# A change to a kernel

A Trainium2 kernel in raw Bass. Each change is traced through the code before it is run; then its result is given, and at the end why.

## The inputs

From the reference program:

~~~python
D_MODEL = 1024
BATCH = 1
SEQ = 1024
DEPTH = 2
GRID_W = 64
CTX_LEN = 256
F32 = jnp.float32
ALPHA = (2.0 * DEPTH) ** 0.25
BETA = (8.0 * DEPTH) ** -0.25
LN_EPS = 1e-5
NORM_EPS = 1e-6
NEG = -1e30
GLA_HEADS = 4
GLA_DK = 64
GLA_DV = 128
GLA_RANK = 16
GLA_TAU = 16.0
GLA_CHUNK = 64
NA_HEADS = 8
NA_DH = 64
NA_KH = 8
NA_KW = 16
ML_HEADS = 4
ML_DQK = 64
ML_DV = 128
ML_CHUNK = 64
SW_HEADS = 8
SW_KV_HEADS = 2
SW_DH = 64
SW_WINDOW = 128
SW_BLOCK = 128
ROPE_BASE = 10000.0
GLA_W = GLA_HEADS * GLA_DV
NA_W = NA_HEADS * NA_DH
ML_W = ML_HEADS * ML_DV
SW_W = SW_HEADS * SW_DH
EVEN_SPLITS = (GLA_HEADS * GLA_DK, GLA_HEADS * GLA_DK, GLA_W, GLA_W, 2 * GLA_RANK, NA_W, NA_W, NA_W, NA_W)
ODD_SPLITS = (ML_HEADS * ML_DQK, ML_HEADS * ML_DQK, ML_W, ML_W, 4 * ML_HEADS, SW_W, SW_KV_HEADS * SW_DH, SW_KV_HEADS * SW_DH, SW_W)
EVEN_IN = sum(EVEN_SPLITS)
ODD_IN = sum(ODD_SPLITS)
EVEN_OUT = GLA_W + NA_W
ODD_OUT = ML_W + SW_W
N_EVEN = (DEPTH + 1) // 2
N_ODD = DEPTH // 2
def setup_inputs(seed: int = 0) -> dict:
    key = jax.random.key(seed)
    ks = jax.random.split(key, 20)
    def nrm(k, shape, scale):
        return jax.random.normal(k, shape, F32) * scale
    ml_base = jnp.stack([jnp.full((ML_HEADS,), -1.0, F32), jnp.linspace(3.0, 6.0, ML_HEADS, dtype=F32)])
    return {
        'x': nrm(ks[0], (BATCH, SEQ, D_MODEL), 1.0),
        'c': nrm(ks[1], (BATCH, D_MODEL), 1.0),
        'ctx': nrm(ks[2], (BATCH, CTX_LEN, D_MODEL), 1.0),
        'c_ctx': nrm(ks[3], (D_MODEL,), 1.0),
        'w_ada': nrm(ks[4], (DEPTH, D_MODEL, 3 * D_MODEL), 0.5 * D_MODEL ** -0.5),
        'b_ada': nrm(ks[5], (DEPTH, 3 * D_MODEL), 0.02),
        'ln_g': 1.0 + nrm(ks[6], (DEPTH, D_MODEL), 0.02),
        'ln_b': nrm(ks[7], (DEPTH, D_MODEL), 0.02),
        'w_in_even': nrm(ks[8], (N_EVEN, D_MODEL, EVEN_IN), D_MODEL ** -0.5),
        'w_out_even': nrm(ks[9], (N_EVEN, EVEN_OUT, D_MODEL), BETA * EVEN_OUT ** -0.5),
        'gla_gate_w': nrm(ks[10], (N_EVEN, 2, GLA_RANK, GLA_HEADS * GLA_DK), GLA_RANK ** -0.5),
        'gla_gate_b': 2.0 + nrm(ks[11], (N_EVEN, 2, GLA_HEADS * GLA_DK), 0.1),
        'gla_norm_g': 1.0 + nrm(ks[12], (N_EVEN, GLA_W), 0.02),
        'na_rpb': nrm(ks[13], (N_EVEN, NA_HEADS, 2 * NA_KH - 1, 2 * NA_KW - 1), 0.1),
        'w_in_odd': nrm(ks[14], (N_ODD, D_MODEL, ODD_IN), D_MODEL ** -0.5),
        'w_out_odd': nrm(ks[15], (N_ODD, ODD_OUT, D_MODEL), BETA * ODD_OUT ** -0.5),
        'ml_gate_b': ml_base[None, None] + nrm(ks[16], (N_ODD, 2, 2, ML_HEADS), 0.1),
        'ml_norm_g': 1.0 + nrm(ks[17], (N_ODD, ML_W), 0.02),
        'sw_sink': nrm(ks[18], (N_ODD, SW_HEADS), 0.5),
    }
def setup_inputs(seed=0):
    import zlib
    import numpy as np
    out = dict(_drawn_inputs(seed))
    spreads = {}
    factors = {'ctx': 3.936,
     'c_ctx': 3.433,
     'b_ada': 6.716,
     'gla_gate_w': 4.282,
     'gla_gate_b': 8.0,
     'gla_norm_g': 38.57,
     'na_rpb': 64.0,
     'ml_norm_g': 60.042,
     'sw_sink': 64.0}
    for name, (base, spread) in spreads.items():
        noise = np.random.default_rng([zlib.crc32(name.encode()), seed]).standard_normal(out[name].shape)
        drawn = base * np.exp(spread * noise) if base else spread * noise
        out[name] = jnp.asarray(drawn.astype(out[name].dtype))
    for name, factor in factors.items():
        out[name] = (out[name] * factor).astype(out[name].dtype)
    return out
~~~

## The kernel

This version passes the check below. Parts that the changes do not touch are left out, as marked.

~~~python
from collections import namedtuple
from contextlib import ExitStack
import numpy as np
import concourse.bass as bass
from concourse import mybir
ALU = mybir.AluOpType
ACT = mybir.ActivationFunctionType
AX_X = mybir.AxisListType.X
F32 = mybir.dt.float32
P = 128
D = 1024
KT = D // P
LAT = 1024
CTX = 256
T = CTX + LAT
NT = T // P
CT = CTX // P
# ... lines 18 to 25 left out
DH = 64
QSCALE = DH ** -0.5
# ... lines 28 to 44 left out
VG = 8 * 3 + CT
GATE_ROWS = 64
WBUFS = 5
CHUNKS_ALL = [(0, CTX), (CTX, 512), (CTX + 512, 512)]
CHUNKS_LAT = CHUNKS_ALL[1:]
LAST = CTX + 768
TAIL_ACT = 5
FAST = (((0, 256), (512, 256)), ((CTX, 192), (CTX + 384, 192)))
NORMS = ([(0, 512), (512, 512), (LAST, 256)], [(0, 0), (CTX, 384), (CTX + 384, 384), (LAST, 256)])
# ... lines 54 to 56 left out
                  ("reset", 512), ("mask", 3 * CHUNK)):
    CONST[_name] = (_off, _w)
    _off += _w
# ... lines 60 to 66 stand in the diff
GATES_AT = 2 * LAT
GATES_SUM_AT = GATES_AT + 32 * KT
TABLES_W = GATES_SUM_AT + P
# ... lines 70 to 103 left out
N_UNITS = (len(units_even(0)), len(units_odd(0)))
def early_gate(l, f):
    return l == 1 and f >= 4
# ... lines 107 to 111 left out
def scan_order(d):
    if d == 0:
        return list(range(NT))
# ... lines 115 to 121 stand in the diff
    slots, passed = (sum(s[0] == "gap" for s in main) if marked else len(main)), 0
    units, ropes = [], []
    for s in filler:
        if s[0] in BEHIND:
            ropes.append(s)
# ... lines 127 to 138 left out
    for s in main:
# ... lines 140 to 150 left out
        while done < passed * len(units) // slots:
            out += units[done]
            done += 1
            other = other if under_way() else 0
# ... lines 155 to 192 left out
def paced(l, ci, head, centre, square, scale, following=0.8):
# ... lines 194 to 200 left out
    for t0, n in chunks:
        bank, stage = Slot(), Slot()
        out += [("mm", kind, dest, t0, n, bank, stage, part) for part in range(4)]
        if dest in ("rq", "kk") and t0 >= CTX:
# ... lines 205 to 207 left out
    items = [(h, o, w) for h in range(2) for o, w, _ in unit.chunks] + [None]
# ... lines 209 to 211 left out
def attention(l, fills, others):
    units = [(j, i) for j in range(4) for i in range(N_UNITS[l])]
    steps, n, per = [], len(units), N_UNITS[l]
    def named(x):
        j, i = units[x]
        return ("att", l, j, i), unit_of(("att", l, j, i))
    for x in range(-2, n + 1):
        step = []
        turns = [("ptrans", *named(x), g) for g in range(len(turn_groups(named(x)[1])))] if 0 <= x < n else []
        if 0 <= x < n:
            step.append(("recip", *named(x)))
        new = named(x + 2) if x + 2 < n else None
        if new:
            step += [("scores", *new), ("top", *new, 0)]
        step += turns[:2]
        if new:
            step += [("top", *new, 1), ("exp", *new)]
        step += [("gap",)] + turns[2:] + [("gap",)]
        if 0 <= x - 1 < n:
            step.append(("pv", *named(x - 1)))
        steps.append(step)
    out, at = [], 0
    for j in range(4):
        last = j == 3
        to = len(steps) if last else (j + 1) * per - l
        weave = interleave if l else alternate
        out += weave([s for step in steps[at:to] for s in step], fills[j])
        at = to
        if not last:
            to = (j + 1) * per + 3
            out += weave([s for step in steps[at:to] for s in step], others[j])
            at = to
    return [("one_bank", l, True)] + out + [("one_bank", l, False)]
def scans(l, fills):
    steps = [dict(l=l, p=p, i=i, t=(scan_order(0)[i], scan_order(1)[i]), wanted=(l == 0 or i >= CT))
             for p in range(2) for i in range(NT)]
    for q in steps:
        q["second"] = q["t"][0] in scan_order(1)[:q["i"]]
        assert q["second"] == (q["t"][1] in scan_order(0)[:q["i"]])
        q["d"] = (0, 1) if q["t"][0] < q["t"][1] else (1, 0)
        q["t"] = tuple(sorted(q["t"]))
    out, main = [], []
    for x in range(2 * NT + 3):
        if x in (NT, NT + 3):
            out += interleave(main, fills[x > NT])
            main = []
        now, one, two, three = (steps[x - y] if 0 <= x - y < 2 * NT else None for y in range(4))
        turned = three and three["second"] and three["wanted"]
        if l:
            main += [("rows_store",), ("ml_load", now)] if x == 0 else []
            main += [("lin_norm", three)] * bool(turned) + ([("ml_update", two), ("ml_past", two)] if two else [])
            main += [("ml_load", steps[x + 1])] if x + 1 < 2 * NT else []
            main += [("ml_attend", one)] * bool(one) + ([("ml_keys", now), ("ml_mask", now)] if now else [])
            main += [("ml_inside", two)] * bool(two) + [("lin_turn", three, Slot())] * bool(turned)
            main += [("lin_out", two)] * bool(two) + [("lin_square", two)] * bool(two and two["second"] and two["wanted"])
            main += [("lin_mul", now)] * bool(now) + [("gap",)]
            continue
        main += [("lin_square", three)] * bool(turned) + ([("lin_chunk", two, 0), ("lin_inside", two)] if two else [])
        main += [("lin_attend", one)] * bool(one) + [("lin_scale", now)] * bool(now) + [("lin_chunk", two, 1)] * bool(two)
        main += [("lin_keys", one)] * bool(one) + [("lin_out", two)] * bool(two) + [("gap",)]
        main += [("lin_norm", three), ("lin_turn", three, Slot())] if turned else []
        main += [("lin_mul", now)] * bool(now) + [("gap",)]
    return out + interleave(main, fills[2])
# ... lines 275 to 287 left out
def fast_projection(l, ps):
    out = []
    for g in range(KT // 2):
        first, middle, second, third = (Slot() for _ in range(4))
# ... lines 292 to 305 left out
def norm(l, ci):
    out = []
    for f in range(KT):
        out.append(("centre", l, ci, f))
    out += [("square_sum", l, ci), ("rstd", l, ci)]
    out += [("scale", l, ci, f) for f in range(KT)]
    return out if l else out + [("next", ci, f) for f in range(KT)]
# ... lines 313 to 334 stand in the diff
        out += project((group, j, w), w, chunks_q if w == "q" else CHUNKS_ALL)
    return out if group == "na" else out + values(group, j)
def between(products, extra):
    ends = [i + 1 for i, s in enumerate(products)
            if s[0] != "mm" and (i + 1 == len(products) or products[i + 1][0] == "mm")
            or s[0] == "mm" and s[7] == 3 and (i + 1 == len(products) or products[i + 1][0] == "mm")]
    out, at, used = [], 0, 0
    for n, e in enumerate(ends):
        out += products[at:e]
        at = e
# ... lines 345 to 351 left out
def cut_after(steps, n):
    at = [i for i, x in enumerate(steps) if x[0] == "pair"][n]
    return steps[:at], steps[at:]
ROW_PARTS = ((0, CTX + 512), (CTX + 512, T))
def make_schedule():
# ... lines 357 to 385 left out
    s += q[:4] + sum(([turn, x] for turn, x in zip(turns, q[4:])), []) + turns[4:]
    s += [("banks", 2)]
    k, v = project(("ml", 1, "k"), "k", CHUNKS_ALL), values("ml", 1)
    vv, kk = project(("sw", 0, "v"), "vv", CHUNKS_ALL), project(("sw", 0, "k"), "kk", CHUNKS_ALL)
    first = k[:4] + v[:8] + k[4:8] + vv[:4] + k[8:] + v[8:] + vv[4:]
# ... lines 391 to 401 stand in the diff
        at = last.index(("top", ("att", 1, j, i), unit_of(("att", 1, j, i)), 1)) + 1
        last[at:at] = x
    s += last + [("banks", 6)]
# ... lines 405 to 411 left out
    for n, st in enumerate(s):
        if st[0] == "pair":
            last_use[st[4]] = n
    for n, st in enumerate(s):
        st = list(st)
# ... lines 417 to 430 left out
        at = {"mm": 5, "ada": 3, "ada_turn": 3, "lin_turn": 2, "rows_turn": 2, "gate0": 2, "gate_sums": 2, "gates": 3, "gates_sum": 3, "fast": 5, "pair": 4}.get(st[0])
        if at is not None and st[at] is not None:
            fresh, slot = st[at] not in banks, st[at]
# ... lines 434 to 444 left out
        if st[0] in ("mm", "rope"):
            staged = st[2] == "gate" or (st[2] in ("rq", "kk") and st[3] >= CTX)
            st[6] = stages.setdefault(st[6], len(stages)) if staged else None
        if st[0] in ("gates", "gates_sum"):
# ... lines 449 to 455 stand in the diff
BANK_OF, FORMER, BANK_TURN, BEFORE_ATT = {}, {}, {0: -1, 1: -2}, {}
SCHEDULE = make_schedule()
LAST_PRODUCT = {s[1]: s for s in SCHEDULE if s[0] == "mm" and s[2] != "lr"}
FIRST = [("ada", 0, _f) for _s in SCHEDULE if _s[0] == "ada" and _s[3] is None for _f in _s[2]]
# ... lines 460 to 462 left out
               list(TILE_PAIRS[_s[1]]) if _s[0] == "tile_sum" and _s[2] == 0 else
# ... lines 464 to 466 left out
WEIGHT_AT = {k: n for n, k in enumerate(PLAN)}
# ... lines 468 to 485 left out
def readers(pair):
    if pair[0] in ("gla", "ml"):
        return [("lin_pe", pair[0] == "ml", pair[1]), ("lin_dve", pair[0] == "ml", pair[1])]
    return [("att_pe", int(pair[0] == "sw"), pair[1])]
def before(uid, n=1):
    _, l, j, i = uid
# ... lines 492 to 514 left out
    def at(self, key):
        name, value = self.known[key] if self.known is not None else ("vector_done", 1)
        return self.sems[name], value
# ... lines 518 to 524 left out
def build(nc, a, known):
    with ExitStack() as stack:
        def sb(name, shape):
            return stack.enter_context(nc.sbuf_tensor(name, shape, F32))
        def bank(name, n=1):
# ... lines 530 to 532 left out
        at, up = c.at, c.up
        hT = sb("hT", [P, KT, T])
        yT = sb("yT", [P, KT, T])
        weights = sb("weights", [P, WBUFS, KT, P])
        pair = sb("pair", [P, 2, 2 * T + VG * P])
        kvT = sb("kvT", [P, T])
        kvV = sb("kvV", [P, NT, P])
# ... lines 540 to 543 left out
        vstage = sb("vstage", [P, 2, 512])
# ... lines 545 to 553 left out
        mixed = bank("mixed", 3)
        SCB = mixed[:, 512:1536]
        turned = bank("turned", 2)
# ... lines 557 to 560 left out
        PJ = [bank("proj0"), mixed[:, 1024:1536], SC[:, 0:512], SC[:, 512:1024], MI, OV]
# ... lines 562 to 629 left out
        def lin(at, n=2):
# ... lines 631 to 699 left out
        def token_part(m, k):
            if m == 5:
                return yT[:, 2 * k:2 * k + 2, 0:HALF // 2]
            ap = tables[:, 2 * LAT + (0 if m == 6 else 4) * HALF:]
            if m == 4 and k == 2:
                ap, k = pair[:, 1, 2 * T + VG * P - HALF:], 0
            elif m == 4 and k == 3:
                ap, k = gate_w, 0
            return ap[:, k * HALF:(k + 1) * HALF].rearrange("p (h n) -> p h n", h=2)
        def halves(ap):
            return ap.rearrange("p (h n) -> p h n", h=2)
        def half_at(x):
            return slice(CTX + x * HALF, CTX + (x + 1) * HALF)
# ... lines 713 to 764 left out
        def step_before(q, first=0, by=1):
# ... lines 766 to 925 left out
        def _(pe):
# ... lines 927 to 973 left out
            def s_fast(l, ps, g, m, u):
# ... lines 975 to 978 left out
                if m == 1:
                    pe.wait_ge(*at(("tsum", l, ps)))
                    pe.wait_ge(*at(("weight", one)))
# ... lines 982 to 985 left out
                elif m == 4:
                    pe.wait_ge(*at(("weight", two)))
# ... lines 988 to 1006 left out
            def s_mm(kind, dest, t0, n, u, stage, part):
                w = WEIGHT_AT.get(kind)
                src = yT if dest == "out" else hT
                if part == 0:
                    pe.wait_ge(*at(("lr_loaded",) if dest == "lr" else ("weight", w)))
# ... lines 1012 to 1014 left out
                    if kind[:2] == ("ml", 0):
                        for ci in norms_of(t0, n):
                            pe.wait_ge(*at(("h1", ci)))
                    if dest == "out" and kind[2] == 0:
                        for f in range(KT):
                            early = early_gate(kind[1], f)
                            pe.wait_ge(*at(("y_turned", kind[1], f) if early else ("gated", kind[1], f, CHUNKS_ALL[chunk_of(t0)][0])))
# ... lines 1022 to 1036 left out
                for k in range(2 * part, 2 * part + 2):
                    if dest == "lr":
                        pe.wait_ge(*at(("modulated", k)))
                        rows = slice(32 * (k % 3), 32 * (k % 3 + 1))
# ... lines 1041 to 1062 left out
            def s_pair(g, m, part, u, stage):
                one, two = tile_of(g, 0), tile_of(g, 1)
                left = {1: one[:, 0:4], 6: sum_two, 2: one[:, 4:8], 7: two[:, 0:4], 5: sum_one, 4: two[:, 4:8], 3: one[:, 4:8]}[m]
                if part == 0:
                    if m in (1, 6, 5) or m == 7 or (m == 4 and not kept_apart(g)):
                        wait_bank(pe, u)
                    if m == 1:
                        for kind in TILE_PAIRS[g]:
                            pe.wait_ge(*at(("weight", WEIGHT_AT[kind])))
                    if m == 6:
                        pe.wait_ge(*at(("token_parts", 1, 3)))
# ... lines 1074 to 1081 stand in the diff
                    if m == 3:
                        pe.wait_ge(*at(("quarter", g, 5)))
                        pe.wait_ge(*at(("tile_sum", g, 3)))
                to = halves(PJ[BANK_OF[u]][:, 0:HALF])
# ... lines 1086 to 1095 left out
            def s_gates(t0, n, u, stage):
                pe.wait_ge(*at(("tables",)))
                for ci in norms_of(t0, n):
                    pe.wait_ge(*at(("h1", ci)))
                wait_bank(pe, u)
                for k in range(KT):
                    rows = slice(32 * (k % 4), 32 * (k % 4) + 32)
# ... lines 1103 to 1105 left out
            def s_gates_sum(t0, n, u, stage):
                pe.wait_ge(*at(("staged", stage)))
# ... lines 1108 to 1110 left out
            def s_scores(uid, unit):
                _, l, j, i = uid
                if i == 0:
                    for w in (("rq",) if l else ("q", "k")):
                        pe.wait_ge(*at(("filled", "sw" if l else "na", j, w)))
                    if l:
                        pe.wait_ge(*at(("filled", "sw", 0, "kk")))
                        pe.wait_ge(*at(("filled", "sw", 0, "vv")))
                    if j == 0:
                        pe.wait_ge(*at(("lin_dve", l, 1)))
                        pe.wait_ge(*at(("lin_act", l, 1)))
                        pe.wait_ge(*at(("proj_free", BEFORE_ATT[l])))
# ... lines 1123 to 1127 left out
                for part in ("ctx", "lat") if unit.ctx_first else ("lat", "ctx"):
                    if part == "lat" and not unit.nk:
                        continue
                    for hh in range(2):
                        rows = slice(hh * DH, (hh + 1) * DH)
# ... lines 1133 to 1142 left out
            def s_ptrans(uid, unit, g):
# ... lines 1144 to 1159 left out
            def s_pv(uid, unit):
                _, l, j, i = uid
                vals = kvV[:, :, :] if l else pg(att_slot(l, j))
                if l == 0 and i == 0:
                    pe.wait_ge(*at(("filled", "na", j, "v")))
# ... lines 1165 to 1254 left out
                        last = nc.tensor.matmul(out_of(1, h, x), buf(q, "at")[:, o:o + P], pv(lin_slot(1, p))[:, t, h, 0:VW],
                                                start=False, stop=True, skip_group_check=True)
# ... lines 1257 to 1291 left out
                            last = nc.tensor.matmul(out_of(l, h, x)[r, :], buf(q, "at")[r, o:o + CHUNK],
                                                    pv(lin_slot(l, p))[r, t, h, 0:P], start=False,
                                                    stop=False, skip_group_check=True)
                done(last, ("inside", l, p, i))
            def s_lin_chunk(q, n):
# ... lines 1297 to 1300 left out
                if n == 0 and i == 0:
                    pe.wait_ge(*at(("filled", "gla", p, "v0")))
# ... lines 1303 to 1360 left out
        def _(dve):
            V = nc.vector
            def link(ins, *keys):
                ins.then_inc(*up("vector_done", *keys))
                dve.wait_ge(*c.last("vector_done"))
            def s_setup():
# ... lines 1367 to 1373 left out
                pairs = [x.rearrange("p (k n) -> p k n", n=2) for x in (cond, rstat[:, :])]
# ... lines 1375 to 1382 left out
            def s_ada_turn(l, fs, u):
                dve.wait_ge(*at(("ada_turn", l, fs[0])))
                turned = ada_turn_bank(fs, u).rearrange("p (f n) -> p f n", n=32)[:, :, 0:2]
# ... lines 1386 to 1394 left out
            def s_modulate(k):
                dve.wait_ge(*at(("x", k)))
                for w, (t0, n) in ((1, (0, CTX)), (0, (CTX, LAT))):
                    link(V.tensor_scalar(hT[:, k, t0:t0 + n], hT[:, k, t0:t0 + n], mods[:, 0, 8 + k, w:w + 1],
                                         mods[:, 0, k, w:w + 1], ALU.mult, ALU.add),
                         *([] if w else [("modulated", k)]))
            def s_mm(kind, dest, t0, n, u, stage, part):
# ... lines 1402 to 1413 stand in the diff
                        dve.wait_ge(*at(r))
                    link(V.tensor_copy(value_tiles(kind, t0), two_tiles(u)), ("proj_free", u),
                         *([("filled", *kind)] if t0 + n == T else []))
                elif dest == "gate":
                    l, f = kind[1], kind[2]
                    e, y = vstage[:, stage % 2, 0:n], yT[:, f, t0:t0 + n]
                    if early_gate(l, f):
                        dve.wait_ge(*at(("gate_read", stage)))
                        link(V.tensor_copy(y, ps), ("proj_free", u))
                        dve.wait_ge(*at(("staged", stage)))
                        link(V.tensor_tensor(y, y, e, ALU.mult), ("gate_early", f, t0), ("stage_used", stage))
                        return
                    dve.wait_ge(*at(("y_turned", l, f)))
                    dve.wait_ge(*at(("gate_read", stage)))
                    link(V.tensor_tensor(y, y, ps, ALU.mult), ("proj_free", u))
                    dve.wait_ge(*at(("staged", stage)))
                    link(V.tensor_tensor(y, y, e, ALU.mult), ("gated", l, f, t0), ("stage_used", stage))
                elif dest == "out":
                    l, f = kind[1], kind[2]
                    i = RESID_AT[(l, f, t0)]
                    dve.wait_ge(*at(("proj", u)))
# ... lines 1435 to 1453 left out
            def s_tsum(l, ps, x):
                t0, n = FAST[l][ps]
                b11, b12, b21, b22 = (yT[:, k:k + 4, t:t + n] for k in (0, 4) for t in (t0, t0 + n))
                t1, t2, t4 = (token_sum(l, ps, m) for m in (5, 6, 4))
                if x == 0:
                    if l == 0:
                        dve.wait_ge(*at(("att_pe", 0, 3)))
# ... lines 1461 to 1467 left out
            def s_fast(l, ps, g, m, u):
# ... lines 1469 to 1472 left out
                first, second = (x_stage[r1 % 4][:, x:x + n] for x in (0, n)), (x_stage[r2 % 4][:, x:x + n] for x in (0, n))
                (res11, res12), (res21, res22) = first, second
                kept, fifth, u2, u3 = (partial(x, n) for x in range(4))
                def gate(f, half):
# ... lines 1477 to 1489 left out
                    link(V.tensor_tensor(u2, ps_, kept, ALU.add), ("proj_free", u), ("first_used", l, ps, g))
# ... lines 1491 to 1509 left out
            def s_rope(kind, dest, t0, n, u, stage):
                dve.wait_ge(*at(("staged", stage)))
# ... lines 1512 to 1516 left out
                else:
                    slot, prev = pair_slot(kind)
                    for r in readers(prev) if t0 == CTX else []:
                        dve.wait_ge(*at(r))
                    dst, key = pq(slot)[:, t0:t0 + n], ("filled", "sw", kind[1], "rq")
                lo = t0 - CTX
                link(V.stream_shuffle(dst, st, [(r + 16) % 32 for r in range(32)]))
# ... lines 1524 to 1544 stand in the diff
                link(V.scalar_tensor_tensor(out=dst, in0=dst, scalar=scale, in1=tables[:, LAT + lo:LAT + lo + n],
                                            op0=ALU.mult, op1=ALU.mult))
                link(V.scalar_tensor_tensor(out=st, in0=st, scalar=scale, in1=tables[:, lo:lo + n],
                                            op0=ALU.mult, op1=ALU.mult))
                link(V.tensor_tensor(dst, dst, st, ALU.add), ("stage_used", stage), ("rotated", *kind, t0),
                     *([("filled", "sw", kind[1], "rq")] if (t0 + n == T) != bool(kind[1] % 2) else []))
            def s_pair(g, m, part, u, stage):
# ... lines 1552 to 1556 left out
                dve.wait_ge(*at(("pair", g, m)))
                if m == 6:
                    dve.wait_ge(*at(("first_copied", g)))
                    link(V.tensor_tensor(upper, ps, upper, ALU.add), ("proj_free", u))
                    return
                if m == 7:
                    link(V.tensor_tensor(lower, ps, upper, ALU.add), *([("third_made", g)] if kept_apart(g) else [("proj_free", u)]))
                    return
                tile, half = QUARTER_OF[m]
                kind, t0 = TILE_PAIRS[g][tile], CTX + half * HALF
# ... lines 1567 to 1585 stand in the diff
                        link(V.tensor_copy(y, ps), *free)
                    else:
                        link(V.tensor_tensor(y, ps, other, ALU.add), *free)
# ... lines 1589 to 1609 stand in the diff
                dve.wait_ge(*at(("scores", uid)))
                lo, n = unit_cols(unit)
                if before(uid, 3):
                    dve.wait_ge(*at(("turned", before(uid, 3), turned_by(before(uid, 3), hh))))
# ... lines 1614 to 1621 left out
            def s_recip(uid, unit):
# ... lines 1623 to 1627 left out
            def s_ptrans(uid, unit, g):
                _, l, j, i = uid
                if g % 2:
                    dve.wait_ge(*at(("turned", uid, g)))
# ... lines 1632 to 1635 left out
            def s_pv(uid, unit):
                _, l, j, i = uid
# ... lines 1638 to 1673 left out
                    link(V.tensor_tensor(two(weigh(q)), two(weigh(q)), by_heads(q, "add"), ALU.add), ("masked", q["p"], q["i"]))
# ... lines 1675 to 1682 left out
                link(V.tensor_tensor(two(buf(q, "at")), attended(), two(weigh(q)), ALU.mult), ("attend_done", 1, p, i))
# ... lines 1684 to 1695 left out
            def s_lin_mul(q):
                l, p, i = q["l"], q["p"], q["i"]
                slot = lin_slot(l, p)
                dve.wait_ge(*at(("scale" if l else "scale_act", l, p, i)))
                if l:
                    dve.wait_ge(*at(("decays", p, i)))
                    if (p, i) == (0, 0):
                        dve.wait_ge(*at(("rows_turned", NT - 2)))
# ... lines 1704 to 1735 left out
                link(V.tensor_tensor(two(buf(q, "at")), of_two(2), by_heads(q, "mask"), ALU.mult), ("attend_done", l, p, i))
# ... lines 1737 to 1797 left out
            def s_rows(part):
                lo, hi = ROW_PARTS[part]
                dve.wait_ge(*at(("gates_filled", hi)))
                for ci in norms_of(lo, hi - lo):
                    dve.wait_ge(*at(("spill", ci)))
                if part == 0:
                    dve.wait_ge(*at(("att_pe", 0, 3)))
# ... lines 1805 to 1822 left out
                first, then = slice(CTX - 1, None, -1), slice(T - 1, CTX - 1, -1)
# ... lines 1824 to 1842 left out
            def s_centre(l, ci, f):
                t0, n = NORMS[l][ci]
                if f == 0:
                    dve.wait_ge(*at(("sum", l, t0)))
# ... lines 1847 to 1884 left out
            def s_blend():
                scale, shift = mods[:, 1, 8:16, :], mods[:, 1, 0:8, :]
# ... lines 1887 to 1890 left out
            def s_next(ci, f):
                t0, n = NORMS[0][ci]
                dve.wait_ge(*at(("h1_made", ci, f)))
                y = yT[:, f, t0:t0 + n]
# ... lines 1895 to 1902 stand in the diff
                    "lin_attend": s_lin_attend, "lin_keys": s_lin_keys, "lin_chunk": s_lin_chunk, "lin_out": s_lin_out, "lin_norm": s_lin_norm, "rows": s_rows,
                    "centre": s_centre, "square_sum": s_square_sum, "scale": s_scale, "blend": s_blend, "next": s_next}
            for s in SCHEDULE:
# ... lines 1906 to 1908 left out
        def _(act):
            def link(ins, *keys):
                ins.then_inc(*up("scalar_done", *keys))
                act.wait_ge(*c.last("scalar_done"))
            def run(out, in_, func, keys=(), **kw):
                link(nc.scalar.activation(out, in_, func, **kw), *keys)
# ... lines 1915 to 1918 left out
            def s_gates(t0, n, u, stage):
                act.wait_ge(*at(("proj", u)))
                act.wait_ge(*at(("stage_used", stage - 2)))
                run(vstage[:, stage % 2, 0:n], PJ[BANK_OF[u]][:, 0:n], ACT.Copy, [("staged", stage), ("proj_free", u)])
            def s_gates_sum(t0, n, u, stage):
                act.wait_ge(*at(("proj", u)))
# ... lines 1925 to 1931 left out
            def s_early_copy():
                def copy(w, t0, n, keys=()):
                    run((pq if w == "q" else pk)(0)[:, t0:t0 + n], early_bank(w, t0), ACT.Copy, keys,
                        scale=QSCALE if w == "q" else 1.0)
                act.wait_ge(*at(("early", "q")))
                for t0, n in CHUNKS_LAT:
                    copy("q", t0, n)
                act.wait_ge(*at(("early", "k")))
                copy("q", 0, CTX, [("filled", "gla", 0, "q")])
                for t0, n in CHUNKS_ALL:
                    copy("k", t0, n, [("filled", "gla", 0, "k")] if t0 + n == T else [])
            def s_mm(kind, dest, t0, n, u, stage, part):
                if part != 3:
                    return
# ... lines 1946 to 1952 stand in the diff
                    if stage >= 2:
                        act.wait_ge(*at(("stage_used", stage - 2)))
                    else:
# ... lines 1956 to 1961 left out
                    else:
                        run(st, ps, ACT.Copy, [("staged", stage), ("proj_free", u)],
                            scale=QSCALE if dest == "rq" else 1.0)
# ... lines 1965 to 1968 left out
                elif dest == "v":
                    ci = chunk_no(t0)
                    if kind[1]:
                        act.wait_ge(*at(("v_stored", kind[1] - 1, t0)))
                    tiles_of = kvV[:, t0 // P:(t0 + n) // P, :]
# ... lines 1974 to 1979 stand in the diff
                else:
                    slot, prev = pair_slot(kind)
                    for r in readers(prev) if prev and t0 in (0, CTX) else []:
# ... lines 1983 to 1987 left out
                    run(dst, ps, ACT.Copy, [("proj_free", u)] + ([("filled", *kind)] if t0 + n == T else []),
                        scale=QSCALE if scaled else 1.0)
            def s_pair(g, m, part, u, stage):
# ... lines 1991 to 1993 left out
                if m == 1:
                    act.wait_ge(*at(("pair", g, 1)))
                    if g:
                        act.wait_ge(*at(("gated_quarter" if kept_apart(g - 1) else "quarter", g - 1, 3)))
# ... lines 1998 to 2002 left out
                act.wait_ge(*at(("stage_used", stage - 2)))
                e = vstage[:, stage % 2, 0:HALF]
                if kind[0] == "sw":
                    act.wait_ge(*at(("pair", g, 2)))
                    run(e, ps, ACT.Copy, [("staged", stage), ("proj_free", u)])
                    return
                if not kept_apart(g):
                    act.wait_ge(*at(("quarter", g, m)))
                    src = yT[:, kind[2], half_at(QUARTER_OF[m][1])]
                elif m == 2:
                    act.wait_ge(*at(("pair", g, 2)))
                    src = ps
# ... lines 2015 to 2021 stand in the diff
                if m not in (1, 5):
                    return
                n = FAST[l][ps][1]
                act.wait_ge(*at(("fast", l, ps, g, m)))
                if (ps, g, m) == (0, 0, 1):
                    for stage in LAST_STAGES[l]:
                        act.wait_ge(*at(("stage_used", stage)))
# ... lines 2029 to 2033 left out
            def s_exp(uid, unit):
                _, l, j, i = uid
# ... lines 2036 to 2043 left out
            def s_ptrans(uid, unit, g):
                if g % 2:
                    return
                act.wait_ge(*at(("turned", uid, g)))
# ... lines 2048 to 2051 left out
            def s_gate0(x, u):
                act.wait_ge(*at(("gate", x)))
# ... lines 2054 to 2096 left out
            def s_lin_turn(q, u):
                l, p, i = q["l"], q["p"], q["i"]
                act.wait_ge(*at(("proj", u)))
# ... lines 2100 to 2119 left out
            def s_rows_turn(t, u):
                act.wait_ge(*at(("proj", u)))
                src = PJ[BANK_OF[u]][:, 0:6 * GATE_ROWS].rearrange("p (i g r) -> p i g r", i=6, g=2)[:, :, :, 0:4]
# ... lines 2123 to 2140 left out
            def s_scale(l, ci, f):
                t0, n = NORMS[l][ci]
                act.wait_ge(*at(("scaled", l, ci, f)))
                if l == 0:
                    parts = [(1, 0, CTX), (0, CTX, n)] if t0 == 0 else [(0, t0, t0 + n)]
                    for w, lo, hi in parts:
                        run(hT[:, f, lo:hi], yT[:, f, lo:hi], ACT.Identity,
                            ([("h1_made", ci, f)] + ([("h1", ci)] if f == KT - 1 else [])) if w == 0 else [],
                            scale=blend[:, 0, f, w:w + 1], bias=blend[:, 1, f, w:w + 1])
# ... lines 2150 to 2152 left out
                scale = {"scale": col("ln_g", l * 8 + f)} if tail(l, ci) else {}
# ... lines 2154 to 2163 left out
        def _(pool):
            def s_ptrans(uid, unit, g):
                if uid[1] and g == len(turn_groups(unit)) - 1:
                    _, l, j, i = uid
                    t0 = max(x[0] for x in CHUNKS_LAT if x[0] <= unit.t * P)
                    pool.wait_ge(*at(("pt", uid, g)))
                    pool.wait_ge(*at(("gate_early", 4 + j, t0)))
                    at_col = 2 * len(unit.chunks) * P
                    sums = prob_t[i % 2][:, at_col:at_col + P]
                    pool.tensor_tensor(sums, sums, unit_tokens(yT[:, 4 + j, :], unit), ALU.mult).then_inc(
                        *up("pool_done", ("sums_gated", uid)))
            def s_recip(uid, unit):
                pool.wait_ge(*at(("recip", uid)))
                if before(uid, 2):
                    two_back = before(uid, 2)
                    pool.wait_ge(*at(("turned", two_back, len(turn_groups(unit_of(two_back))) - 1)))
                sums = stat[:, number(uid) % 4, 6:8].unsqueeze(2).broadcast_to([P, 2, DH])
                pool.tensor_copy(sums_wide[uid[3] % 2].rearrange("p (h n) -> p h n", h=2), sums).then_inc(
                    *up("pool_done", ("sums_wide", uid)))
# ... lines 2183 to 2188 stand in the diff
                if x == 0:
                    pool.wait_ge(*at(("weight", WEIGHT_AT[TILE_PAIRS[g][1]])))
                    if g:
                        pool.wait_ge(*at(("pair", g - 1, 5)))
                    else:
                        pool.wait_ge(*at(("rows_stored",)))
                    linked(pool.tensor_tensor(sum_one, a21, a22, ALU.add), ("tile_sum", g, 0))
                elif x == 1:
                    pool.wait_ge(*at(("weight", WEIGHT_AT[TILE_PAIRS[g][0]])))
                    linked(pool.tensor_tensor(a21, a11, a21, ALU.subtract), ("tile_sum", g, 1))
                elif x == 2:
                    if g:
                        pool.wait_ge(*at(("pair", g - 1, 6)))
                    linked(pool.tensor_tensor(sum_two, sum_one, a11, ALU.subtract), ("tile_sum", g, 2))
# ... lines 2203 to 2209 stand in the diff
    return c.new
def constants():
    i = np.arange(P)
# ... lines 2213 to 2242 left out
def weight_tiles(w):
# ... lines 2244 to 2251 left out
    def columns(kind):
# ... lines 2253 to 2257 left out
        if k in ("gla", "ml"):
            src, p = (we if k == "gla" else wod), kind[1]
# ... lines 2260 to 2321 left out
def declare(nc, arrays):
    a = {n: nc.dram_tensor(f"in_{n}", v.shape, F32, kind="ExternalInput").ap() for n, v in arrays.items()}
    a["x1T"] = nc.dram_tensor("x1T", (KT, P, T), F32, kind="Internal").ap()
    a["values"] = nc.dram_tensor("values", (4, T, P), F32, kind="Internal").ap()
    a["rows"] = nc.dram_tensor("rows", (GATE_ROWS, 2, T), F32, kind="Internal").ap()
# ... lines 2327 to 2333 left out
    for _ in range(2):
# ... lines 2335 to 2339 left out
~~~

## The check

Each version is built for the chip and then run in the instruction-level simulator with its race detector on. The run must end, and the outputs must be finite and agree with the reference within bounds. A version can fail by a data race, a semaphore race, a deadlock, NaN or inf, wrong values, a read of memory that it has not written, or a refusal by the build. The simulator fills memory that was never written with NaN and refuses most reads of bytes that still belong to an earlier tile. The race detector takes semaphore waits and drains, with what follows from them, as order. Queue order serves between TensorE's matmuls and transposes, except in the row-tile case below; on another engine it does not order a compute instruction's write after an earlier compute instruction's read, whatever the distance. It also counts as data races, when nothing orders them, two engines on one PSUM bank and 32-partition quadrant, reads included; two matmuls from different row tiles of one tiling mode into one bank and quadrant; and two Pool instructions in which different Q7 cores both read or both write the same 16 partitions, the cores being counted from each operand's start partition. A wait on an engine's compute instruction covers its earlier compute instructions. Most reads of SBUF or PSUM bytes last written under another tensor's name are refused, padding included.

## Change 1, to the kernel above

~~~diff
--- before.py
+++ after.py
@@ -60,7 +60,7 @@
 CONST_W = _off
 HALF = LAT // 2
 SPARE_W = 2 * HALF
-TILE_PAIRS = ((("gate", 1, 4), ("gate", 1, 5)), (("gate", 1, 6), ("gate", 1, 7)), (("sw", 0, "q"), ("sw", 1, "q")),
+TILE_PAIRS = ((("gate", 1, 4), ("gate", 1, 5)), (("sw", 0, "q"), ("sw", 1, "q")), (("gate", 1, 6), ("gate", 1, 7)),
               (("gate", 1, 0), ("gate", 1, 1)), (("sw", 2, "q"), ("sw", 3, "q")), (("gate", 1, 2), ("gate", 1, 3)))
 PRODUCTS = (1, 6, 2, 7, 5, 4, 3)
 QUARTER_OF = {2: (0, 0), 5: (1, 1), 4: (1, 0), 3: (0, 1)}
@@ -115,7 +115,7 @@
     return list(range(CT - 1, -1, -1)) + list(range(NT - 1, CT - 1, -1))
 class Slot:
     pass
-BEHIND = ("rope", "vgather", "gate_sums", "token_parts", "token_last", "tile_sum", "quarter_gated")
+BEHIND = ("rope", "vgather", "gate_sums", "token_parts", "token_last", "tile_sum", "quarter_gated", "quarter_turned")
 def interleave(main, filler):
     out, done, other = [], 0, 0
     marked = any(s[0] == "gap" for s in main)
@@ -313,22 +313,26 @@
 def kept_apart(g):
     kind = TILE_PAIRS[g][0]
     return kind[0] == "gate" and not early_gate(*kind[1:])
-def pair_products(g, following=None):
-    x1, x2, y1, y2, y3 = (Slot() for _ in range(5))
-    slot = {1: x1, 2: x1, 6: y1, 7: y2, 5: x2, 4: y2 if kept_apart(g) else y3, 3: x2}
-    stage = {m: Slot() for m in QUARTER_OF}
-    gate = TILE_PAIRS[g][0][0] == "gate"
-    out = []
-    for m in PRODUCTS:
-        steps = [("pair", g, m, part, slot[m], stage.get(m)) for part in range(2)]
-        late = {7: 2, 4: 5, 3: 4}.get(m)
-        gated = [("quarter_gated", g, late, stage[late])] if late and gate else []
-        out += steps[:1] + gated + steps[1:]
-        if m == 7:
-            out.append(("tile_sum", g, 3))
-        if following is not None and m in (5, 4):
-            out += [("tile_sum", following, x) for x in ((0, 1) if m == 5 else (2,))]
-    return out + ([("quarter_gated", g, 3, stage[3])] if gate else [])
+def pair_products(gs, following=None):
+    out, behind = [], []
+    for n, g in enumerate(gs):
+        x1, x2, y1, y2, y3 = (Slot() for _ in range(5))
+        slot = {1: x1, 2: x1, 6: y1, 7: y2, 5: x2, 4: y2 if kept_apart(g) else y3, 3: x2}
+        stage = {m: Slot() for m in QUARTER_OF}
+        rows = [[("pair", g, m, part, slot[m], stage.get(m))] for m in PRODUCTS for part in range(2)]
+        rows[0] += behind
+        name = "quarter_gated" if TILE_PAIRS[g][0][0] == "gate" else "quarter_turned"
+        places = {2: 7, 5: 10, 4: 13} if name == "quarter_gated" else {2: 6, 5: 10, 4: 12}
+        for m, at in places.items():
+            rows[at].append((name, g, m, stage[m]))
+        behind = [(name, g, 3, stage[3])]
+        rows[6].append(("tile_sum", g, 3))
+        after = gs[n + 1] if n + 1 < len(gs) else following
+        if after is not None:
+            for x in range(3):
+                rows[10 + x].append(("tile_sum", after, x))
+        out.append(rows)
+    return [sum(rows, []) for rows in out], behind
 def qkv(group, j, chunks_q=CHUNKS_ALL):
     out = []
     for w in ("q", "v", "k") if group == "na" else ("q", "k"):
@@ -391,11 +395,20 @@
     for x in range(4):
         first.insert(12 + 8 * x, ("token_parts", 1, x))
     second = kk + [("tile_sum", 0, x) for x in range(3)]
-    pairs = [pair_products(g, g + 1 if g + 1 < len(TILE_PAIRS) else None) for g in range(len(TILE_PAIRS))]
-    s += scans(1, [first, second[:-3], second[-3:] + [("token_last", 1)] + pairs[0] + pairs[1] + pairs[2]])
-    (one, two), (three, four) = cut_after(pairs[3], 11), cut_after(pairs[5], 3)
+    early, behind = pair_products((0, 1, 2), 3)
+    third = second[-3:] + sum(early, [])
+    at = third.index(next(x for x in third if x[0] == "pair" and x[2] == 6))
+    third[at:at] = [("token_last", 1, k) for k in range(4)]
+    s += scans(1, [first, second[:-3], third])
+    pairs, end = pair_products((3, 4, 5))
+    pairs[0][1:1] = behind
+    pairs[2] += end
+    (one, two), (three, four) = cut_after(pairs[0], 11), cut_after(pairs[2], 3)
+    turned = [x[0] for x in three].index("quarter_turned") + 1
+    pairs[1] += three[:turned]
+    three = three[turned:]
     four, five = cut_after(four, 7)
-    last = attention(1, [one, pairs[4], four, []], [two, three, five])
+    last = attention(1, [one, pairs[1], four, []], [two, three, five])
     singles = weight_sums(1, 0) + weight_sums(1, 1) + weight_sums(1, 2)
     places = [((2, i), singles[i:i + 1]) for i in range(8)] + [((3, i), singles[8 + i:9 + i]) for i in range(4)]
     for (j, i), x in places + [((3, 6), token_sums(1, 0)[:2]), ((3, 7), token_sums(1, 0)[2:])]:
@@ -449,7 +462,7 @@
             st[4] = stages.setdefault(st[4], len(stages))
         if st[0] == "pair" and st[5] is not None:
             st[5] = stages.setdefault(st[5], len(stages))
-        if st[0] == "quarter_gated":
+        if st[0] in ("quarter_gated", "quarter_turned"):
             st[3] = stages[st[3]]
         out.append(tuple(st))
     return out
@@ -1074,8 +1087,10 @@
                         pe.wait_ge(*at(("tile_sum", g, 2)))
                     if m == 2:
                         pe.wait_ge(*at(("first_copied", g)))
+                    if m == 5 and kept_apart(g):
+                        pe.wait_ge(*at(("exp_read", g, 2)))
                     if m == 7:
-                        pe.wait_ge(*at(("token_last", 1)))
+                        pe.wait_ge(*at(("token_last", 1, 3)))
                         pe.wait_ge(*at(("tile_sum", g, 1)))
                     if m == 4 and kept_apart(g):
                         pe.wait_ge(*at(("third_made", g)))
@@ -1402,12 +1417,7 @@
                 if part != 3:
                     return
                 ps = PJ[BANK_OF[u]][:, 0:n]
-                if dest == "vv":
-                    dve.wait_ge(*at(("proj", u)))
-                    dve.wait_ge(*at(("sum", 0, LAST)))
-                    link(V.tensor_copy(kvV[:, t0 // P:(t0 + n) // P, :], ps.rearrange("p (t n) -> p t n", n=P)),
-                         ("proj_free", u), *([("filled", "sw", 0, "vv")] if t0 + n == T else []))
-                elif dest == "vt":
+                if dest == "vt":
                     dve.wait_ge(*at(("proj", u)))
                     prev = pair_slot(kind)[1]
                     for r in readers(prev) if prev and t0 == 0 else []:
@@ -1524,21 +1534,6 @@
                 link(V.tensor_tensor(dst, dst, tables[:, LAT + lo:LAT + lo + n], ALU.mult))
                 link(V.tensor_tensor(st, st, tables[:, lo:lo + n], ALU.mult))
                 link(V.tensor_tensor(dst, dst, st, ALU.add), ("stage_used", stage), *([key] if t0 + n == T else []))
-            def s_token_parts(l, k):
-                if k == 0:
-                    dve.wait_ge(*at(("rows_turned", NT - 2)))
-                    dve.wait_ge(*at(("gates_filled", T)))
-                    for ci in range(len(NORMS[0])):
-                        dve.wait_ge(*at(("h1", ci)))
-                b11, b12, b21, b22 = (halves(hT[:, f, half_at(x)]) for f in (k, k + 4) for x in range(2))
-                link(V.tensor_tensor(token_part(5, k), b12, b11, ALU.subtract))
-                link(V.tensor_tensor(token_part(6, k), b22, token_part(5, k), ALU.subtract))
-                link(V.tensor_tensor(token_part(4, k), b21, token_part(6, k), ALU.subtract), ("token_parts", l, k))
-            def s_token_last(l):
-                for kind in (("ml", 1, "q"), ("ml", 1, "k"), ("sw", 0, "kk"), ("ml", 1, "v0"), ("sw", 0, "vv")):
-                    dve.wait_ge(*at(("filled", *kind)))
-                b12, b22 = (hT[:, f:f + 4, half_at(1)] for f in (0, 4))
-                link(V.tensor_tensor(b12, b22, b12, ALU.subtract), ("token_last", l))
             def rotate(kind, t0, n, st, stage, scale):
                 dst, lo = rotated_queries(kind[1])[:, t0:t0 + n], t0 - CTX
                 link(V.stream_shuffle(dst, st, [(r + 16) % 32 for r in range(32)]))
@@ -1567,19 +1562,9 @@
                 other = upper if m == 3 or (m == 4 and kept_apart(g)) else lower
                 free = [("quarter", g, m)] + ([("proj_free", u)] if m != 5 else [])
                 if kind[0] == "sw":
-                    if kind[1] < 2:
-                        for r in readers(("ml", 0)):
-                            dve.wait_ge(*at(r))
-                    else:
-                        dve.wait_ge(*at(("att_pe", 1, 0)))
-                        for r in readers(("ml", 1)):
-                            dve.wait_ge(*at(r))
-                    st = vstage[:, stage % 2, 0:HALF]
-                    if m == 2:
-                        dve.wait_ge(*at(("staged", stage)))
-                    else:
-                        link(V.tensor_tensor(st, ps, other, ALU.add), *free)
-                    rotate(kind, t0, HALF, st, stage, QSCALE)
+                    if m != 2:
+                        dve.wait_ge(*at(("stage_used", stage - 2)))
+                        link(V.tensor_tensor(vstage[:, stage % 2, 0:HALF], ps, other, ALU.add), *free)
                 elif not kept_apart(g):
                     y = yT[:, kind[2], half_at(half)]
                     if m == 2:
@@ -1589,21 +1574,35 @@
                 elif m == 2:
                     y = yT[:, kind[2], half_at(half)]
                     dve.wait_ge(*at(("y_turned", kind[1], kind[2])))
-                    dve.wait_ge(*at(("gate_read", stage)))
+                    dve.wait_ge(*at(("exp_read", g, 2)))
                     link(V.tensor_tensor(y, y, ps, ALU.mult), *free)
                 else:
                     link(V.tensor_tensor(upper if m == 3 else lower, ps, other, ALU.add), *free)
+            def s_quarter_turned(g, m, stage):
+                tile, half = QUARTER_OF[m]
+                kind = TILE_PAIRS[g][tile]
+                if kind[1] < 2:
+                    for r in readers(("ml", 0)):
+                        dve.wait_ge(*at(r))
+                else:
+                    dve.wait_ge(*at(("att_pe", 1, 0)))
+                    for r in readers(("ml", 1)):
+                        dve.wait_ge(*at(r))
+                if m == 2:
+                    dve.wait_ge(*at(("staged", stage)))
+                rotate(kind, CTX + half * HALF, HALF, vstage[:, stage % 2, 0:HALF], stage, QSCALE)
             def s_quarter_gated(g, m, stage):
                 tile, half = QUARTER_OF[m]
                 _, l, f = TILE_PAIRS[g][tile]
+                if not kept_apart(g):
+                    return
                 t0 = CTX + half * HALF
                 e, y = vstage[:, stage % 2, 0:HALF], yT[:, f, half_at(half)]
                 dve.wait_ge(*at(("staged", stage)))
-                if kept_apart(g) and m != 2:
+                if m != 2:
                     dve.wait_ge(*at(("y_turned", l, f)))
                     link(V.tensor_tensor(y, y, upper if m == 3 else lower, ALU.mult))
-                link(V.tensor_tensor(y, y, e, ALU.mult), ("gate_early", f, t0) if early_gate(l, f) else ("gated", l, f, t0),
-                     ("stage_used", stage), ("gated_quarter", g, m))
+                link(V.tensor_tensor(y, y, e, ALU.mult), ("gated", l, f, t0), ("stage_used", stage), ("gated_quarter", g, m))
             def s_top(uid, unit, hh):
                 _, l, j, i = uid
                 st = stat[:, number(uid) % 4, :]
@@ -1895,8 +1894,7 @@
                 link(V.tensor_scalar(y, y, col("ln_g", f), col("ln_b", f), ALU.mult, ALU.add), ("x_after", 0, ci, f))
             part = {"setup": s_setup, "ada": s_ada, "ada_turn": s_ada_turn,
                     "modulate": s_modulate, "mm": s_mm, "fast": s_fast, "wsum": s_wsum, "tsum": s_tsum,
-                    "token_parts": s_token_parts, "token_last": s_token_last, "pair": s_pair,
-                    "quarter_gated": s_quarter_gated,
+                    "pair": s_pair, "quarter_gated": s_quarter_gated, "quarter_turned": s_quarter_turned,
                     "rope": s_rope, "top": s_top, "recip": s_recip, "ptrans": s_ptrans, "pv": s_pv,
                     "gate_sums": s_gate_sums, "lin_scale": s_lin_scale, "lin_mul": s_lin_mul, "ml_keys": s_ml_keys,
                     "ml_mask": s_ml_mask, "ml_attend": s_ml_attend, "ml_update": s_ml_update,
@@ -1946,7 +1944,7 @@
                 ps = PJ[BANK_OF[u]][:, 0:n]
                 if dest == "out":
                     return
-                if dest in ("vv", "vt"):
+                if dest == "vt":
                     return
                 act.wait_ge(*at(("proj", u)))
                 if stage is not None:
@@ -1974,6 +1972,10 @@
                     run(tiles_of, ps.rearrange("p (t n) -> p t n", n=P), ACT.Copy, [("proj_free", u)])
                     nc.scalar.dma_start(a["values"][kind[1], t0:t0 + n, :].rearrange("(t p) n -> p t n", p=P), tiles_of).then_inc(
                         *up(f"values_stored{ci}", ("v_stored", kind[1], t0), by=16))
+                elif dest == "vv":
+                    act.wait_ge(*at(("sum", 0, LAST)))
+                    run(kvV[:, t0 // P:(t0 + n) // P, :], ps.rearrange("p (t n) -> p t n", n=P), ACT.Copy,
+                        [("proj_free", u)] + ([("filled", "sw", 0, "vv")] if t0 + n == T else []))
                 elif dest == "kk":
                     act.wait_ge(*at(("lin_pe", False, 1)))
                     run(kvT[:, t0:t0 + n], ps, ACT.Copy, [("proj_free", u)])
@@ -2015,7 +2017,7 @@
                 else:
                     act.wait_ge(*at(("quarter", g, m)))
                     src = upper if m == 3 else lower
-                run(e, src, ACT.Exp, [("gate_read", stage)], scale=-1.0)
+                run(e, src, ACT.Exp, [("exp_read", g, m)], scale=-1.0)
                 run(e, e, ACT.Ln, bias=col("one", 0))
                 run(e, e, ACT.Exp, [("staged", stage)], scale=-1.0)
             def s_fast(l, ps, g, m, u):
@@ -2183,6 +2185,21 @@
             def linked(ins, *keys):
                 ins.then_inc(*up("pool_done", *keys))
                 pool.wait_ge(*c.last("pool_done"))
+            def s_token_parts(l, k):
+                if k == 0:
+                    pool.wait_ge(*at(("rows_turned", NT - 2)))
+                    pool.wait_ge(*at(("gates_filled", T)))
+                    for ci in range(len(NORMS[0])):
+                        pool.wait_ge(*at(("h1", ci)))
+                b11, b12, b21, b22 = (halves(hT[:, f, half_at(x)]) for f in (k, k + 4) for x in range(2))
+                linked(pool.tensor_tensor(token_part(5, k), b12, b11, ALU.subtract))
+                linked(pool.tensor_tensor(token_part(6, k), b22, token_part(5, k), ALU.subtract))
+                linked(pool.tensor_tensor(token_part(4, k), b21, token_part(6, k), ALU.subtract), ("token_parts", l, k))
+            def s_token_last(l, k):
+                for kind in (("ml", 1, "q"), ("ml", 1, "k"), ("sw", 0, "kk"), ("ml", 1, "v0"), ("sw", 0, "vv")):
+                    pool.wait_ge(*at(("filled", *kind)))
+                b12, b22 = (hT[:, f, half_at(1)] for f in (k, k + 4))
+                linked(pool.tensor_tensor(b12, b22, b12, ALU.subtract), ("token_last", l, k))
             def s_tile_sum(g, x):
                 one, two = tile_of(g, 0), tile_of(g, 1)
                 a11, a12, a21, a22 = one[:, 0:4], one[:, 4:8], two[:, 0:4], two[:, 4:8]
@@ -2203,7 +2220,16 @@
                 else:
                     pool.wait_ge(*at(("pair", g, 2)))
                     linked(pool.tensor_tensor(a12, a12, sum_two, ALU.subtract), ("tile_sum", g, 3))
-            part = {"ptrans": s_ptrans, "recip": s_recip, "tile_sum": s_tile_sum}
+            def s_quarter_gated(g, m, stage):
+                tile, half = QUARTER_OF[m]
+                f = TILE_PAIRS[g][tile][2]
+                if kept_apart(g):
+                    return
+                e, y = vstage[:, stage % 2, 0:HALF], yT[:, f, half_at(half)]
+                pool.wait_ge(*at(("staged", stage)))
+                linked(pool.tensor_tensor(y, y, e, ALU.mult), ("gate_early", f, CTX + half * HALF), ("stage_used", stage))
+            part = {"ptrans": s_ptrans, "recip": s_recip, "tile_sum": s_tile_sum, "token_parts": s_token_parts,
+                    "token_last": s_token_last, "quarter_gated": s_quarter_gated}
             for s in SCHEDULE:
                 if s[0] in part:
                     part[s[0]](*s[1:])
~~~

### Trace

1. The diff, in order.
- TILE_PAIRS: the `sw 0/1` pair becomes group 1, `gate 6/7` group 2.
- BEHIND gains `quarter_turned`.
- `pair_products` takes several groups, numbers rows and carries the m = 3 follow-up into the next group.
- `make_schedule`: four `token_last` steps, new cuts, `quarter_turned(4,3)` moved forward.
- Stage numbering also covers `quarter_turned`.
- PE: m = 5 waits `exp_read`; m = 7 waits `token_last 3`.
- `vv` copy into kvV moves from DVE to ACT.
- `token_parts` and `token_last` move from DVE to Pool (hT, yT, tables, pair, gate_w).
- Rotation of `sw` quarters splits off into `s_quarter_turned`; `s_pair` gains a `stage_used` wait for m != 2.
- Early gating moves to Pool; `gate_read` becomes `exp_read` for pairs.

2. Row numbers. PRODUCTS is (1,6,2,7,5,4,3) with two parts each: m=1 rows 0-1, m=6 2-3, m=2 4-5, m=7 6-7, m=5 8-9, m=4 10-11, m=3 12-13. Stages go to m = 2,5,4,3 in that order, as b, b+1, b+2, b+3. Every follow-up sits after its pair (2 at row 6 or 7, 5 at 10, 4 at 12 or 13, 3 in the next row 0 or, for group 5, at the end), so `stages[st[3]]` finds its key.

3. Does the new DVE wait `stage_used, stage - 2` stall on its own engine? For `sw`, m=5 (row 9) needs b-1, the previous group's m=3, released in row 0. m=4 (row 11) needs b, released by the turn at row 6. m=3 (row 13) needs b+1, released at row 10. In the next group, ACT at m=2 needs b+2, released at row 12. Each release precedes its wait in list order, by at least two rows. The placement of BEHIND steps within `interleave` is in left-out lines; no printed line reverses this order.

4. Release of b-1 for group 1: Pool runs `quarter_gated(0,3)`. It waits for `staged`, made by ACT after `quarter(0,3)`, made by DVE in row 13 of group 0. Ahead of it on Pool are `tile_sum(1,0..2)`, waiting for weights and for `pair` (0,5) and (0,6), all earlier. No ring forms.

5. Early gating on Pool: `y` is written by DVE with key `quarter`; ACT waits `("quarter", g, m)`, runs Exp, Ln, Exp and posts `staged`; Pool waits for that. So y and e are both ordered. The following writer of that vstage half waits `stage_used`, now in pool_done. The consumer `s_ptrans` waits `("gate_early", 4 + j, t0)` with t0 256 or 768, which equals `CTX + half * HALF`. `quarter_gated(2,3)` lands inside attention j=0, while its f=6 is read at j=2.

6. Kept-apart groups: m=2 DVE multiplies in y after `exp_read(g,2)`, and ACT posts that key for every Exp reaching the changed line. m=5 overwrites `lower`; Exp of 5 reads it; m=4 overwrites it at row 11. `quarter_gated(g,5)` at row 10 waits `staged`, so the Exp is done. m=3 writes `upper` while gated 4 (now row 13) reads `lower`: disjoint. Gated 3 is carried to the next group, whose ACT m=1 waits `gated_quarter, g-1, 3`. `upper` is protected.

7. PE m=5 waits `exp_read(g,2)`: ACT issues it after m=2, needing stage_used of the prior m=4, released in the prior group's rows. For g=3 that is Pool's gated(2,4), for g=5 DVE's turned(4,4). Satisfiable.

8. `token_parts` on Pool: DVE's own order vanished. token_part 5 writes `yT[:, 2k:2k+2, 0:256]`, bytes that DVE `s_next` writes after h1, and the spill DMA reads. Does Pool wait for the spill? Not by name. `rows_turned NT - 2` remains; that turn consumes rows for tiles 8-9, which `s_rows(1)` makes, and s_rows waits `("spill", ci)` for norms of its range while DVE, linked at each instruction, has done part 0 too. The PE wait on the rows is left out, but the turn has to consume those bytes. This also covers `att_pe 0 3` for the tail of `pair[:, 1]`. tables and gate_w are guarded by `gates_filled T`. Each subtract is `linked`, so the chain 5, 6, 4 on Pool has a wait between each instruction and the following one. All operands are SBUF, so Pool's lack of PSUM access is no obstacle.

9. `token_last` overwrites b12 of hT. The five `filled` waits persist, now including ACT's `vv`. token_parts reads of b12 precede on Pool, linked. PE m=1, 6 and 2 can run before it; in this product scheme they need token_part 6 and untouched quarters, and m=7 waits for k=3, which covers k=0..2. Its insertion stands before pair m=6, after the `kk` units; `filled kk` comes from an earlier DVE rope.

10. `vv` on ACT: `proj` is waited before the branch, `sum 0 LAST` is retained. ACT may read PSUM and write SBUF. Does DVE still touch kvV? Layer-1 projections follow PE's waits for h1 of every chunk, given at `("ml", 0)`, so the layer-0 norms that lead to h1 are done before `proj(u)`. The DMA reads of `values` finished before the layer-0 attention used the gathered values. Closed on printed lines.

11. Rotation destinations: groups 0-2 lie in fills[2], from x = NT+3 = 13, after the last p=0 step at x=12, so `readers(("ml", 0))` completes. The `filled` flag: tile 0 ends with m=3 (t0+n == T), tile 1 ends with m=4 (first half), matching the condition. For j=2, `quarter_turned(4,3)` is needed before scores(2), at step 2·per. `three[:turned]` moves it into fill 1, which ends at 2·per-1, so it lies ahead. att_pe(1,0) belongs to step per+2, inside others[0], before fill 1.

12. Cuts: pairs[0] cut at row 11, pairs[2] at row 3, then 10; concatenation one, two, pairs[1], three, four, five keeps order. tile_sum(4,0) is in `one`; (4,1) and (4,2) in `two`. `after` gives 1, 2, 3, then 4, 5, so `pair, g - 1` always names the actual predecessor.

13. Weighing. No printed line yields a definite fault. The riskiest access is Pool's write of token_part 5 over yT's context columns after the spill, closed through `dve.wait_ge(*at(("spill", ci)))` and `rows_turned`. Next comes the DVE self-wait on `stage_used`, which depends on the unseen placement of BEHIND steps; if that failed it would be a hang. The forecast is a pass.

Verdict before the run: it passes the check (chance of passing: 73 in 100).

### Result

The version passed the check. It also gave the right result on a Trainium2 chip.

## Why change 1 passed

A near version failed with a data race:

~~~text
PsumBankConflict: PSUM bank conflict (core 0): DVE READ(mixed) and the earlier Activation READ(mixed) both use PSUM bank 2, partitions 0-31, and nothing orders them: the earlier instruction is Activation instruction #857 and engine DVE is only synchronized with Activation instructions through #851.
Prior Instruction I-15700 : ACT Activation wait:S[tensor_done]>=692 out=[dt.float32@vstage_set+512:[[1024, 128], [1, 512]]] in=[dt.float32@mixed_set:[[1536, 128], [1, 512]], 0, -1, 0] func=ActivationFunctionType.Exp  update:S[scalar_done]++1
[cut]
~~~

From that version to this one:

~~~diff
--- before.py
+++ after.py
@@ -405,4 +405,7 @@
     pairs[2] += end
     (one, two), (three, four) = cut_after(pairs[0], 11), cut_after(pairs[2], 3)
+    turned = [x[0] for x in three].index("quarter_turned") + 1
+    pairs[1] += three[:turned]
+    three = three[turned:]
     four, five = cut_after(four, 7)
     last = attention(1, [one, pairs[1], four, []], [two, three, five])
@@ -1572,4 +1575,5 @@
                     y = yT[:, kind[2], half_at(half)]
                     dve.wait_ge(*at(("y_turned", kind[1], kind[2])))
+                    dve.wait_ge(*at(("exp_read", g, 2)))
                     link(V.tensor_tensor(y, y, ps, ALU.mult), *free)
                 else:
~~~

The most fragile place is the kept-apart m = 2 quarter, where two engines read one PSUM bank. ACT's Exp takes `src = ps` after `("pair", g, 2)`, and DVE's `link(V.tensor_tensor(y, y, ps, ALU.mult), *free)` reads the same `ps`. Both waits on the matmul can be met together, so only `dve.wait_ge(*at(("exp_read", g, 2)))` separates the reads; ACT posts that key on the Exp itself.

The near version lacks this line. It also lacks the lines that move `quarter_turned(4,3)` forward, but that rotation names no PSUM bank. Its message shows an ACT Exp reading 512 columns of `mixed_set` into `vstage_set`, and a DVE read of PSUM bank 2 synchronized with Activation only through #851, while the Exp is #857. The DVE instruction is not named; it is likely this multiply. The rule comes from the check's text and the PSUM skill page: two engines on one bank and quadrant conflict, reads included.

Before the change, `dve.wait_ge(*at(("gate_read", stage)))` stood here; the diff replaces it with the `exp_read` wait. The added PE wait at m = 5 does not order the DVE read at m = 2.

The passing run and the chip run agree for this version; the near version on a chip is not run.

The trace in hindsight. The forecast was right. Step 6 comes nearest: it cites `exp_read(g,2)`, but for the multiply of y, without naming the bank that ACT and DVE both read, and step 13 does not rank it.

Step 4, "`pair` (0,5) and (0,6), all earlier": the key for x = 0 is `("pair", g - 1, 5)` and for x = 2 `("pair", g - 1, 6)`, so this holds.

Step 11 says j = 2 scores come "at step 2·per"; `steps` starts at x = -2 and scores use x + 2, so unit 2·per falls at index 2·per, which holds.

Step 10's "Closed on printed lines" is false: the gather of `values`, on which it rests, stands in left-out lines. Steps 3, 8, 9 and 10 leaned on left-out lines (`interleave`, the rows' PE wait, other products, the gathered values); the pass settles them for this schedule.

To carry over. When a change renames or moves the waits around a PSUM result read by two engines, check that a wait still orders the two reads against each other, besides ordering each after the matmul.
